# A change to a kernel

A Trainium2 kernel in Tile. Each change is traced through the code before it is run; then its result is given, and at the end why.

## The inputs

From the reference program:

~~~python
D_MODEL = 1024
BATCH = 1
SEQ = 512
DEPTH = 1
GRID_W = 64
CTX_LEN = 256
D_CONV = 1024
CONV_WIDTH = 31
N_HEADS = 8
QK_NOPE = 128
QK_ROPE = 64
V_DIM = 128
Q_LORA = 384
KV_LORA = 256
ROPE_THETA = 10000.0
Q_BLOCK = 128
ATTN_SCALE = (QK_NOPE + QK_ROPE) ** -0.5
D_FF = ((8 * D_MODEL // 3 + 255) // 256) * 256
EPS = 1e-6
_OFF_Q = 2 * D_CONV
_OFF_KV = _OFF_Q + Q_LORA
_OFF_KR = _OFF_KV + KV_LORA
_OFF_GATE = _OFF_KR + QK_ROPE
D_IN = _OFF_GATE + 2 * D_MODEL
kernel_name = "hybrid_conformer_mla_dit_block"
_first_inputs = setup_inputs
_narrow_inputs = setup_inputs
~~~

The reference program's inputs, by name, type and shape:

~~~text
x: float32 [1, 512, 1024]
c: float32 [1, 1024]
ctx: float32 [1, 256, 1024]
c_ctx: float32 [1024]
w_mod: float32 [1, 1024, 6144]
b_mod: float32 [1, 6144]
g_mix: float32 [1, 1024]
g_ffn: float32 [1, 1024]
w_in: float32 [1, 1024, 4800]
g_q: float32 [1, 384]
g_kv: float32 [1, 256]
w_uq: float32 [1, 384, 1536]
w_ukv: float32 [1, 256, 2048]
w_o_mla: float32 [1, 1024, 1024]
w_dw: float32 [1, 31, 1024]
b_dw: float32 [1, 1024]
ln_g: float32 [1, 1024]
ln_b: float32 [1, 1024]
w_pw: float32 [1, 1024, 1024]
w_out: float32 [1, 1024, 1024]
w_13: float32 [1, 1024, 5632]
w_2: float32 [1, 2816, 1024]
g_final: float32 [1024]
~~~

## The kernel

This version passes the check below. Parts that the changes do not touch are left out, as marked.

~~~python
import itertools
from contextlib import ExitStack, contextmanager
import numpy as np
import concourse.bass as bass
import concourse.tile as tile
from concourse import mybir
from concourse._compat import with_exitstack
F32 = mybir.dt.float32
F32R = mybir.dt.float32r
AF = mybir.ActivationFunctionType
ALU = mybir.AluOpType
AX = mybir.AxisListType
ET = mybir.EngineType
PSUM = bass.MemoryType.PSUM
P = 128
D = 1024
KD = D // P
S = 512
C = 256
H = 8
TAPS = 31
PAD = TAPS // 2
FF = 2816
KF = FF // P
EPS = 1e-6
WB = 512
NB0 = 2
NB1 = 7
W_BUFS = 6
MODS = (3, 3, 3)
MCOLS = (2, 4, 7)
UPAD = 544
UW = 520
HW = 258
WARM = (34,)
EARLY = 3
SCALE = (128 + 64) ** -0.5
VEC = {}
_off = 0
for _n, _w in (("cs", 16), ("b_mod", 48), ("g_mix", 8), ("g_ffn", 8), ("g_q", 3), ("g_kv", 2),
               ("b_dw", 8), ("ln_g", 8), ("ln_b", 8), ("g_final", 8)):
    VEC[_n] = (_off, _off + _w)
    _off += _w
NVEC = _off
@with_exitstack
def block_kernel(ctx: ExitStack, tc: tile.TileContext, I, out):
    nc = tc.nc
    pe, act, dve, pool, sp = nc.tensor, nc.scalar, nc.vector, nc.gpsimd, nc.sync
    cp = ctx.enter_context(tc.tile_pool(name="cp", bufs=1))
    wp = ctx.enter_context(tc.tile_pool(name="wp", bufs=3))
    ap = ctx.enter_context(tc.tile_pool(name="ap", bufs=58))
    tp = ctx.enter_context(tc.tile_pool(name="tp", bufs=3))
    sm = ctx.enter_context(tc.tile_pool(name="sm", bufs=4))
    bp = ctx.enter_context(tc.tile_pool(name="bp", bufs=4))
    pp = ctx.enter_context(tc.tile_pool(name="pp", bufs=1, space=PSUM))
    dp = ctx.enter_context(tc.tile_pool(name="dp", bufs=1, space=bass.MemoryType.DRAM))
    spill = [dp.tile([P, S], F32, name=f"spill{i}") for i in range(EARLY)]
    gate_ws = [None] * EARLY
    count = [0]
    def nm(s):
        count[0] += 1
        return f"{s}{count[0]}"
    @contextmanager
    def later(offset):
        tc.cur_priority += offset
        yield
        tc.cur_priority -= offset
    def slot(dt=F32, n=512):
        return ap.tile([P, n], dt, tag="act", name=nm("a"))
    def temp(n=512, dt=F32):
        return tp.tile([P, n], dt, tag="tmp", name=nm("t"))
    def small(n, tag="sm"):
        return sm.tile([P, n], F32, tag=f"{tag}{n}", name=nm("s"))
    def pair():
        return (bp.tile([P, 512], F32R, tag="ph", name=nm("ph"), bufs=3),
                bp.tile([P, 512], F32R, tag="pl", name=nm("pl"), bufs=3))
    def split_scaled(src, hi, lo):
        act.activation(hi, src, AF.Copy, scale=SCALE)
        dve.scalar_tensor_tensor(out=lo, in0=src, scalar=SCALE, in1=hi.bitcast(F32), op0=ALU.mult, op1=ALU.subtract)
    def split(src, hi, lo):
        act.copy(hi, src)
        dve.tensor_tensor(out=lo, in0=src, in1=hi.bitcast(F32), op=ALU.subtract)
    def load_w(src, n=1024):
        raw = wp.tile([P, n], F32, tag="wr", name=nm("wr"))
        sp.dma_start(out=raw, in_=src)
        return raw
    def w_slots(n):
        return tuple([wp.tile([P, WB], F32R, tag=t, name=nm(t), bufs=W_BUFS)[:, 0:min(WB, n - a)] for a in range(0, n, WB)]
                     for t in ("wh", "wl"))
    def wc(tiles, o, n=P):
        return tiles[o // WB][:, o % WB:o % WB + n]
    def w_hi(w, raw):
        for i, h in enumerate(w[0]):
            act.copy(h, raw[:, i * WB:i * WB + h.shape[-1]])
    def w_lo(w, raw, eng=None):
        for i, (h, l) in enumerate(zip(*w)):
            (eng or dve).tensor_tensor(out=l, in0=raw[:, i * WB:i * WB + h.shape[-1]], in1=h.bitcast(F32), op=ALU.subtract)
    def split_w(raw, n=1024, eng=None):
        w = w_slots(n)
        w_hi(w, raw)
        w_lo(w, raw, eng)
        return w
    def wtile(src, n=1024):
        return split_w(load_w(src, n), n)
    def mm3(ps, wh, wl, ah, al, first, last):
        pe.matmul(ps, lhsT=wh, rhs=ah, start=first, stop=False)
        pe.matmul(ps, lhsT=wh, rhs=al, start=False, stop=False)
        pe.matmul(ps, lhsT=wl, rhs=ah, start=False, stop=last)
    def gemm(ps, w, acts, sl=slice(None)):
        wh, wl = w
        n = len(acts)
        for k, (ah, al) in enumerate(acts):
            mm3(ps, wc(wh, k * P), wc(wl, k * P), ah[:, sl], al[:, sl], k == 0, k == n - 1)
    vec = cp.tile([P, NVEC], F32, name="vec")
    sp.dma_start(out=vec, in_=I["vec"])
    cst = cp.tile([P, 1152], F32, name="cst")
    ident, cos_t, sin_t = cst[:, 0:128], cst[:, 128:640], cst[:, 640:1152]
    stackr = cp.tile([P, 512], F32R, name="stackr")
    def v(name, i=None, n=1):
        a, b = VEC[name]
        return vec[:, a:b] if i is None else vec[:, a + i:a + i + n]
    ones = cp.tile([P, P], F32, name="ones")
    dve.memset(ones, 1.0)
    mhalf = cp.tile([P, 4], F32, name="mhalf")
    dve.memset(mhalf, -0.5)
    sc = cp.tile([P, 16], F32, name="sc")
    act.activation(sc, vec[:, 0:16], AF.Silu)
    bm1 = cp.tile([P, 16], F32, name="bm1")
    dve.tensor_scalar(out=bm1[:, 0:8], in0=v("b_mod", 8, 8), scalar1=1.0, scalar2=None, op0=ALU.add)
    dve.tensor_scalar(out=bm1[:, 8:16], in0=v("b_mod", 32, 8), scalar1=1.0, scalar2=None, op0=ALU.add)
    modc = cp.tile([P, 32], F32, name="modc")
    def rstd_cols(ps, n, nb):
        var = small(nb, "var")
        dve.tensor_scalar(out=var, in0=ps, scalar1=1.0 / n, scalar2=EPS, op0=ALU.mult, op1=ALU.add)
        r = small(nb, "rst")
        pool.tensor_tensor(out=r, in0=var, in1=mhalf[:, 0:nb], op=ALU.pow)
        return r
    def spread(r, nb, psp):
        dg = temp(nb * P)
        dve.tensor_tensor(
            out=dg.rearrange("p (b j) -> p b j", b=nb),
            in0=ident.unsqueeze(1).to_broadcast([P, nb, P]),
            in1=r.unsqueeze(2).to_broadcast([P, nb, P]), op=ALU.mult)
        bc = psp(nb * P)
        pe.matmul(bc, lhsT=ones, rhs=dg, start=True, stop=True)
        return bc
    def colsum(ps, sq, nb, first, last):
        for b in range(nb):
            pe.matmul(ps[:, b:b + 1], lhsT=sq[:, b * P:(b + 1) * P], rhs=ones[:, 0:1],
                      start=first and b == 0, stop=last and b == nb - 1)
    def ps_x(n=512):
        return pp.tile([P, 512], F32, tag="x", name=nm("px"), bufs=4)[:, 0:n]
    def ps_s():
        return pp.tile([P, 1024], F32, tag="s", name=nm("ps"), bufs=2)
    hx = [(slot(F32R), slot(F32R)) for _ in range(KD)]
    def wide():
        return bp.tile([P, 768], F32, tag="p", name=nm("p"))
    def mod_steps(c, after, acc):
        acc += [slot(), slot()]
        for kc in range(8):
            for e in range(2):
                md = wide()[:, 0:512]
                dve.tensor_copy(out=md[:, 0:1], in_=after[:, 0:1])
                sp.dma_start(out=md, in_=I["w_mod25"][c, kc, :, e * 512:e * 512 + 512])
                if kc:
                    dve.scalar_tensor_tensor(out=acc[e], in0=md, scalar=sc[:, 2 * kc:2 * kc + 1], in1=acc[e], op0=ALU.mult, op1=ALU.add)
                else:
                    dve.tensor_scalar(out=acc[e], in0=md, scalar1=sc[:, 2 * kc:2 * kc + 1], scalar2=None, op0=ALU.mult)
                yield
    def mod_chunk(c, after):
        acc = []
        pump(mod_steps(c, after, acc), 99)
        return acc
    def mod_cols(c, acc):
        ps = ps_x(8)
        for i in range(8):
            pe.matmul(ps[:, i:i + 1], lhsT=acc[i // 4][:, (i % 4) * P:(i % 4 + 1) * P], rhs=ones[:, 0:1], start=True, stop=True)
        col = modc[:, c * 8:c * 8 + 8]
        dve.tensor_tensor(out=col, in0=ps, in1=bm1[:, 8:16] if c == 2 else v("b_mod", 16 + c * 8, 8), op=ALU.add)
        if c == 0:
            dve.tensor_scalar(out=col, in0=col, scalar1=0.5, scalar2=None, op0=ALU.mult)
        elif c == 2:
            dve.tensor_tensor(out=col, in0=col, in1=v("g_ffn", 0, 8), op=ALU.mult)
    xs, mods, wq, hcs = [], [], [], []
    def md_tile():
        return bp.tile([P, 2 * UW], F32, tag="ur", name=nm("md"), bufs=4)[:, 0:D]
    def row_tile(j):
        t = bp.tile([P, 2 * UPAD], F32, tag="u", name=nm("row"), bufs=2)[:, 0:D]
        sp.dma_start(out=t, in_=I["crow"][:, j * D:j * D + D])
        return t
    def load_md(k):
        t = md_tile()
        sp.dma_start(out=t, in_=I["w_mod1"][k])
        return t
    def load_mod(k):
        t = [slot() for _ in range(2)]
        for j in range(2):
            sp.dma_start(out=t[j], in_=I["w_mod0"][k, :, 512 * j:512 * j + 512])
        mods.append((t, load_md(k)))
        t = wide()[:, 0:384]
        sp.dma_start(out=t, in_=I["w_kv"][k])
        wq.append(t)
    ab = ps_s()
    accx = [ab[:, 0:512], ab[:, 512:1024], ps_x()]
    tiny = ps_x
    def row_dot(md, row, col):
        dve.scalar_tensor_tensor(out=md, in0=md, scalar=1.0, in1=row, op0=ALU.mult, op1=ALU.mult, accum_out=col)
    mod_s = cp.tile([P, 32], F32, name="mod_s")
    def shift_dots(k):
        ps = tiny(2)
        for kc in range(8):
            pe.matmul(ps, lhsT=mods[k][0][kc // 4][:, (kc % 4) * P:(kc % 4 + 1) * P], rhs=sc[:, 2 * kc:2 * kc + 2],
                      start=kc == 0, stop=kc == 7)
        act.copy(mod_s[:, 2 * k:2 * k + 2], ps)
    def scale_dot(k):
        row_dot(mods[k][1], crow, mod_s[:, 16 + k:17 + k])
    def warm(n):
        ps = tiny(P)
        for _ in range(n):
            pe.matmul(ps, lhsT=ones, rhs=ones, start=True, stop=True)
    def shift_scale(k):
        ss = small(2, "ss")
        act.activation(ss[:, 0:1], mod_s[:, 2 * k:2 * k + 1], AF.Identity, bias=v("b_mod", k))
        dve.tensor_scalar(out=ss[:, 1:2], in0=mod_s[:, 16 + k:17 + k], scalar1=bm1[:, k:k + 1], scalar2=v("g_mix", k),
                          op0=ALU.add, op1=ALU.mult)
        return ss
    def pump(it, n):
        for _ in range(n):
            if next(it, it) is it:
                break
    kva, qa, kvac, cw = [], [], [], []
    conv, o_t = [None] * KD, [None] * H
    def mm_steps(ps, w, acts):
        wh, wl = w
        n = len(acts)
        for k, (ah, al) in enumerate(acts):
            a_, b_ = wc(wh, k * P), wc(wl, k * P)
            for i, (l, r) in enumerate(((a_, ah), (a_, al), (b_, ah))):
                pe.matmul(ps, lhsT=l, rhs=r, start=k == 0 and i == 0, stop=k == n - 1 and i == 2)
                yield
    def conv_steps(i, wg=None, wa=None):
        u = bp.tile([P, 2, UPAD], F32R, tag="u", name=nm("u"), bufs=2)
        yield u
        ps = ps_x()
        yield from mm_steps(ps, wg() if wg else wtile(I["w_in"][3 + KD + i]), hx)
        sg = temp()
        act.activation(sg, ps, AF.Tanh, scale=0.5)
        ps = ps_x()
        yield from mm_steps(ps, wa() if wa else wtile(I["w_in"][3 + i]), hx)
        pool.memset(u[:, :, 0:PAD].bitcast(F32), 0.0)
        pool.memset(u[:, :, PAD + S:].bitcast(F32), 0.0)
        dve.scalar_tensor_tensor(out=sg, in0=sg, scalar=1.0, in1=ps, op0=ALU.add, op1=ALU.mult)
        split(sg, u[:, 0, PAD:PAD + S], u[:, 1, PAD:PAD + S])
    def tap_rows(u, g):
        ur = bp.tile([P, 2, UW], F32R, tag="ur", name=nm("ur"), bufs=4)
        for s_ in range(4):
            pool.dma_start(out=ur[32 * s_:32 * s_ + 32].bitcast(F32), in_=u[32 * g:32 * g + 32, :, 8 * s_:8 * s_ + UW].bitcast(F32))
        return ur
    def tap_group(w, ur, g, parts):
        ps = ps_s()
        for q in range(2):
            dst = ps[:, q * 512:q * 512 + HW]
            for m in range(2):
                o = (2 * g + m) * P
                x = 4 * m + HW * q
                mm3(dst, wc(w[0], o), wc(w[1], o), ur[:, 0, x:x + HW], ur[:, 1, x:x + HW], m == 0, m == 1)
        e = bp.tile([P, 2 * HW], F32, tag="e", name=nm("e"), bufs=3)
        act.activation(e.rearrange("p (q n) -> p q n", q=2), ps.rearrange("p (q n) -> p q n", q=2)[:, :, 0:HW], AF.Copy, scale=0.5)
        for j in range(4):
            pool.dma_start(out=parts[j][32 * g:32 * g + 32, :], in_=e[32 * j:32 * j + 32, j:j + S])
    def tap_sum(i, parts):
        a = parts[0]
        conv[i] = a
        dve.scalar_tensor_tensor(out=a, in0=parts[1], scalar=v("b_dw", i), in1=a, op0=ALU.add, op1=ALU.add)
        for t in parts[2:]:
            dve.tensor_tensor(out=a, in0=a, in1=t, op=ALU.add)
    def evac(ps, n=512):
        h, l = slot(F32R), slot(F32R)
        split(ps, h, l)
        return h, l
    vt = {}
    def prep_v(wh, wl, g):
        tiles = []
        for j in range(3):
            ps = ps_x()
            for b in range(2):
                tb = 2 * j + b
                for k in range(2):
                    ah, al = kva[k] if tb < 4 else kvac[k]
                    o = (tb if tb < 4 else tb - 4) * P
                    dst = ps[:, b * 256:(b + 1) * 256]
                    rh, rl = wc(wh, k * 256, 256), wc(wl, k * 256, 256)
                    pe.matmul(dst, lhsT=ah[:, o:o + P], rhs=rh, start=k == 0, stop=False)
                    pe.matmul(dst, lhsT=ah[:, o:o + P], rhs=rl, start=False, stop=False)
                    pe.matmul(dst, lhsT=al[:, o:o + P], rhs=rh, start=False, stop=k == 1)
            tiles.append(evac(ps))
        vt[g] = tiles
    kt = {}
    def prep_kx(wh, wl, base):
        ps = ps_x()
        for k in range(2):
            o = base + k * P
            mm3(ps, wc(wh, o), wc(wl, o), kva[k][0], kva[k][1], k == 0, k == 1)
        return evac(ps)
    def prep_kc(wh, wl, base, h, kx):
        ps = ps_x(C)
        for k in range(2):
            o = base + k * P
            mm3(ps, wc(wh, o), wc(wl, o), kvac[k][0], kvac[k][1], k == 0, k == 1)
        kc = slot(F32R)
        split(ps, kc[:, 0:C], kc[:, C:2 * C])
        kt[h] = (kx, (kc[:, 0:C], kc[:, C:2 * C]))
    qn, qs = {}, {}
    def prep_qn(wh, wl, h):
        ps = ps_x()
        for k in range(3):
            mm3(ps, wc(wh, k * P), wc(wl, k * P), qa[k][0], qa[k][1], k == 0, k == 2)
        qn[h] = slot(F32R), slot(F32R)
        split_scaled(ps, *qn[h])
    def prep_qr(wh, wl):
        ps = ps_x()
        for k in range(3):
            o = 384 + k * P
            mm3(ps, wc(wh, o), wc(wl, o), qa[k][0], qa[k][1], k == 0, k == 2)
        return rope_split(rope_ts(ps))
    def rope_ts(ps):
        ts = []
        for tab in (cos_t, sin_t):
            t = temp()
            dve.tensor_tensor(out=t, in0=ps, in1=tab, op=ALU.mult)
            ts.append(t)
        return ts
    def rope_split(ts):
        o = []
        for t in ts:
            o.append(pair())
            split(t, *o[-1])
        return o
    def rope_sum(ps, terms, e):
        for i, hl in enumerate(terms):
            o = (2 * e + i) * P
            for j, x in enumerate(hl):
                pe.matmul(ps, lhsT=stackr[:, o:o + P], rhs=x, start=i + j == 0, stop=i + j == 2)
    def stack_q(h, terms):
        ps = ps_x()
        rope_sum(ps, terms, h % 2)
        t = slot(F32R)
        act.activation(t, ps, AF.Copy, scale=SCALE)
        dve.scalar_tensor_tensor(out=t[64:128, :], in0=ps[64:128, :], scalar=SCALE, in1=t[64:128, :].bitcast(F32),
                                 op0=ALU.mult, op1=ALU.subtract)
        qs[h] = t
    def prep(h):
        o = h % 2 * D
        n = 640 if o else D
        w = wtile(I["w_uq"][h // 2, :, o:o + n], n)
        if o:
            prep_qn(*w, h)
            kx = prep_kx(*w, n - 256)
            prep_kc(*w, n - 256, h, kx)
            return
        terms = prep_qr(*w)
        prep_qn(*w, h)
        kx = prep_kx(*w, n - 256)
        prep_kc(*w, n - 256, h, kx)
        stack_q(h, terms)
        prep_v(*wtile(I["w_uv"][h // 2], 512), h // 2)
        stack_q(h + 1, terms)
    def scores(h, qb):
        qh, ql = qn[h]
        (kxh, kxl), (kch, kcl) = kt[h]
        s = ps_s()
        q0 = qb * P
        for i, (l, rx_, rc_) in enumerate((
                (qh, kxh, kch), (qh, kxl, kcl), (ql, kxh, kch),
                (qs[h], krh, krc[:, 0:C]), (qs[h], krl, krc[:, C:2 * C]))):
            pe.matmul(s[:, 0:512], lhsT=l[:, q0:q0 + P], rhs=rx_, start=i == 0, stop=i == 4)
            pe.matmul(s[:, 512:768], lhsT=l[:, q0:q0 + P], rhs=rc_, start=i == 0, stop=i == 4)
        nmx = small(1, "nmx")
        dve.reduce_max(nmx, s[:, 0:768], axis=AX.X, negate=True)
        p = wide()
        den = small(1, "den")
        act.activation(p, s[:, 0:768], AF.Exp, bias=nmx, accum_out=den)
        r = small(1, "r")
        dve.reciprocal(r, den)
        act.activation(p, p, AF.Copy, scale=r)
        return p
    def attend(h, ps_, urs):
        g, e = h // 2, h % 2
        po = ps_x()
        w = wtile(I["w_dwx"][h])
        parts = [slot() for _ in range(4)]
        for kb in range(6):
            pt = ps_x()
            for qb in range(4):
                pe.transpose(pt[:, qb * P:(qb + 1) * P], ps_[qb][:, kb * P:(kb + 1) * P], ident)
            ph, pl = pair()
            split(pt, ph, pl)
            vh, vl = vt[g][kb // 2]
            o = (kb % 2) * 256 + e * P
            mm3(po, vh[:, o:o + P], vl[:, o:o + P], ph, pl, kb == 0, kb == 5)
            if 1 <= kb <= 4:
                tap_group(w, urs[kb - 1], kb - 1, parts)
        a = slot()
        act.copy(a, po)
        o_t[h] = a
        return parts
    def gate_steps(i):
        ps = ps_x()
        yield from mm_steps(ps, gate_ws[i], hx)
        t = slot()
        act.activation(t, ps, AF.Tanh, scale=0.5)
        pool.dma_start(out=spill[i], in_=t)
    def gate_w(i, after=None):
        raw = wp.tile([P, D], F32, tag="wr", name=nm("wr"))
        if after is not None:
            act.copy(raw[:, 0:1], after[:, 0:1])
        sp.dma_start(out=raw, in_=I["w_in"][i])
        return split_w(raw)
    def gate(i, after=None, w=None):
        w = w or gate_w(i, after)
        ps = ps_x()
        gemm(ps, w, hx)
        t = slot()
        act.activation(t, ps, AF.Tanh, scale=0.5)
        return t
    sg_mla = [None] * KD
    def gate_mla(i, after=None, w=None):
        sg_mla[i] = gate(19 + KD + i, after, w)
    with tc.manual_schedule(engines={ET.PE, ET.DVE, ET.Activation, ET.Pool, ET.SP}):
        for k in range(KD):
            t = slot()
            sp.dma_start(out=t, in_=I["xT"][:, k, :])
            xs.append(t)
        crow = row_tile(0)
        sp.dma_start(out=ident, in_=I["cst"][:, 0:128])
        for k in range(4):
            load_mod(k)
        ssq = slot()
        for k in range(KD):
            sq = ssq if k == 0 else temp()
            act.activation(sq, xs[k], AF.Square)
            if k:
                dve.tensor_tensor(out=ssq, in0=ssq, in1=sq, op=ALU.add)
        act.activation(crow, crow, AF.Silu)
        warm(WARM[0])
        st = tiny(4)
# ... lines 447 to 455 left out
        for k in range(KD):
# ... lines 457 to 459 left out
            if k == 4:
                WS = [(I["w_qa"][j], D) for j in range(3)] + [(I["w_in"][3 + o], D) for o in (KD, 0, KD + 1, 1)]
                WS += [(I["w_in"][19 + KD - EARLY + i], D) for i in range(EARLY)] + [(I["w_in"][1], D), (I["w_in"][2], D)]
                WS += [(I["w_uq"][0, :, 0:D], D), (I["w_in"][0], D), (I["w_uv"][0], 512)]
                raws, ws, loaded = [load_w(*w_) for w_ in WS[:3]], [], [3]
                sp.dma_start(out=cst[:, 128:1152], in_=I["cst"][:, 128:1152])
                ccrow = row_tile(1)
                mats = slot()
                sp.dma_start(out=mats, in_=I["cst"][:, 1152:1664])
                cs = [slot() for _ in range(4)]
                for j in range(4):
                    sp.dma_start(out=cs[j], in_=I["ctxT"][:, j, :])
                ctxs = [cs[i // 2][:, (i % 2) * C:(i % 2) * C + C] for i in range(KD)]
            hh, hl = hx[k]
            t = temp()
            dve.scalar_tensor_tensor(out=t, in0=xs[k], scalar=ss[:, 1:2], in1=rx if k else bc, op0=ALU.mult, op1=ALU.mult)
            act.activation(hh, t, AF.Identity, bias=ss[:, 0:1])
            if k == 0:
# ... lines 478 to 498 left out
            if k == KD - 1:
                ws.append(split_w(raws.pop(0)))
                raws.append(load_w(*WS[3]))
                loaded[0] = 4
        def squares(srcs, n):
            o = []
            for p_ in srcs:
                sq = slot(n=n)
                act.activation(sq, p_, AF.Square)
                o.append(sq)
            return o
        def added(o):
            for sq in o[1:]:
                dve.tensor_tensor(out=o[0], in0=o[0], in1=sq, op=ALU.add)
            return o[0]
        def diag(r, n):
            dg = slot(n=n)
            dve.tensor_tensor(
                out=dg.rearrange("p (b j) -> p b j", b=n // P),
                in0=ident.unsqueeze(1).to_broadcast([P, n // P, P]),
                in1=r.unsqueeze(2).to_broadcast([P, n // P, P]), op=ALU.mult)
            return dg
        def bcast(dg, n):
            bc = tiny(n)
            pe.matmul(bc, lhsT=ones, rhs=dg, start=True, stop=True)
            o = slot(n=n)
            act.copy(o, bc)
            return o
        def latent_t(srcs, g, bc, dst, n):
            ts = []
            for i, s_ in enumerate(srcs):
                t = slot(n=n)
                dve.scalar_tensor_tensor(out=t, in0=s_, scalar=v(g, i), in1=bc, op0=ALU.mult, op1=ALU.mult)
                act.copy(dst[i][0], t)
                ts.append(t)
            return ts
        def latent_lo(ts, dst):
            for i, t in enumerate(ts):
                dve.tensor_tensor(out=dst[i][1], in0=t, in1=dst[i][0].bitcast(F32), op=ALU.subtract)
# ... lines 538 to 542 left out
        for _ in range(2):
            h_ = slot(F32R)
            kvac.append((h_[:, 0:C], h_[:, C:2 * C]))
        def fill():
            for j in range(3):
                yield from mm_steps(accq[j], ws[j], hx)
            for i in range(2):
                it = conv_steps(i, lambda: ws[3 + 2 * i], lambda: ws[4 + 2 * i])
                us.append(next(it))
                yield from it
            for i in range(EARLY):
                gate_ws[i] = ws[7 + i]
                yield from gate_steps(i)
        def nxt_w(n=1):
            for _ in range(n):
                ws.append(split_w(raws.pop(0), WS[len(ws)][1]))
                if loaded[0] < len(WS):
                    raws.append(load_w(*WS[loaded[0]]))
                    loaded[0] += 1
        def dot():
            k = len(done)
            done.append(k)
            row_dot(mds[k], ccrow, mod_s[:, 24 + k:25 + k])
            if k + 4 < KD:
                mds.append(load_md(k + 4))
        done, us = [], []
        F = fill()
# ... lines 570 to 573 left out
        kq = added(squares(accx[0:2], S))
        pump(F, 9)
        colsum(st_kv, kq, 4, True, True)
        r_kv = rstd_cols(st_kv, 256, 4)
# ... lines 578 to 580 left out
        dg_kv = diag(r_kv, S)
        pump(F, 14)
        bc_kv = bcast(dg_kv, S)
        act.copy(stackr, mats)
        pump(F, 9)
        qq = squares(accq[0:1], S)
        rope_sum(accx[2], tk, 0)
# ... lines 588 to 591 left out
        dve.tensor_tensor(out=krl, in0=accx[2], in1=krh.bitcast(F32), op=ALU.subtract)
        pump(F, 18)
        qq += squares(accq[1:2], S)
        dve.tensor_tensor(out=qq[0], in0=qq[0], in1=qq[1], op=ALU.add)
# ... lines 596 to 598 left out
        dot()
        pump(F, 23)
        qq += squares(accq[2:3], S)
        q2 = slot()
# ... lines 603 to 605 left out
        dot()
        pump(F, 6)
        for i, sq in enumerate(cq):
            colsum(st_c, sq, 2, i == 0, i == KD - 1)
        r_c = rstd_cols(st_c, D, 2)
        dg_c = diag(r_c, C)
        pump(F, 4)
        colsum(st_q, qq[0], 4, True, True)
        r_q = rstd_cols(st_q, 384, 4)
        dot()
        dg_q = diag(r_q, S)
        pump(F, 14)
        bc_q = bcast(dg_q, S)
        tq = latent_t([accq[0], accq[1], q2], "g_q", bc_q, qa, S)
        nxt_w()
        latent_lo(tq, qa)
        dot()
        pump(F, 10)
        rc = bcast(dg_c, C)
        dot()
# ... lines 626 to 628 left out
        dot()
        pump(F, 14)
        ssc = cp.tile([P, 16], F32, name="ssc")
        dve.tensor_tensor(out=ssc[:, 0:8], in0=mod_s[:, 0:16].rearrange("p (k e) -> p k e", e=2)[:, :, 1], in1=v("b_mod", 0, 8), op=ALU.add)
        dve.tensor_tensor(out=ssc[:, 8:16], in0=mod_s[:, 24:32], in1=bm1[:, 0:8], op=ALU.add)
        dve.tensor_tensor(out=ssc[:, 8:16], in0=ssc[:, 8:16], in1=v("g_mix", 0, 8), op=ALU.mult)
        nxt_w()
        pump(F, 24)
        ts = []
        for k in range(KD + 1):
            if k < KD:
                t = temp(C)
                dve.scalar_tensor_tensor(out=t, in0=ctxs[k], scalar=ssc[:, 8 + k:9 + k], in1=rc, op0=ALU.mult, op1=ALU.mult)
                hc = slot(F32R)
                hcs.append((hc[:, 0:C], hc[:, C:2 * C]))
                act.activation(hcs[k][0], t, AF.Identity, bias=ssc[:, k:k + 1])
                ts.append(t)
            if k:
                dve.scalar_tensor_tensor(out=hcs[k - 1][1], in0=ts[k - 1], scalar=ssc[:, k - 1:k], in1=hcs[k - 1][0].bitcast(F32),
# ... lines 648 to 650 left out
            if k:
                pump(F, 6)
        nxt_w()
        pump(F, 12)
        nxt_w()
        pump(F, 12)
        pkv = ps_x()
        gemm(pkv[:, 0:C], ws[10], hcs)
        pump(F, 12)
        gemm(pkv[:, C:2 * C], ws[11], hcs)
        kq = squares([pkv[:, 0:C], pkv[:, C:2 * C]], C)
        nxt_w()
        wu = ws[12]
        kq = added(kq)
        pump(F, 99)
        colsum(st_c2, kq, 2, True, True)
        r_c2 = rstd_cols(st_c2, 256, 2)
        terms = prep_qr(*wu)
        dg_c = diag(r_c2, C)
        nxt_w()
        prep_qn(*wu, 0)
        bc_c = bcast(dg_c, C)
        pkr = ps_x(C)
        gemm(pkr, ws[13], hcs)
        latent_lo(latent_t([pkv[:, 0:C], pkv[:, C:2 * C]], "g_kv", bc_c, kvac, C), kvac)
        nxt_w()
        split(pkr, krc[:, 0:C], krc[:, C:2 * C])
        stack_q(0, terms)
        kx = prep_kx(*wu, 768)
        stack_q(1, terms)
        prep_kc(*wu, 768, 0, kx)
        prep_v(*ws[14], 0)
    parts = None
    for h in range(H):
        urs = [tap_rows(us[h], g) for g in range(4)]
        pr = [scores(h, qb) for qb in range(2)]
        if h < 6:
            it = conv_steps(h + 2)
            us.append(next(it))
            pump(it, 24)
        pr += [scores(h, qb) for qb in range(2, 4)]
        if h < 6:
            pump(it, 99)
        if parts:
            tap_sum(h - 1, parts)
        if h + 1 < H:
            prep(h + 1)
        if h == 6:
            gate_mla(0, o_t[4])
        if h == 7:
            gate_mla(1, o_t[5])
            gate_mla(2, o_t[5])
        parts = attend(h, pr, urs)
    tap_sum(7, parts)
    for i in range(3, KD):
        gate_mla(i, o_t[6])
    if True:
        maccs = [[], [], []]
        mods_it = itertools.chain(*(mod_steps(i, o_t[7], maccs[i]) for i in range(3)))
        tot = slot()
        for i in range(1, KD):
            dve.tensor_tensor(out=tot, in0=conv[0] if i == 1 else tot, in1=conv[i], op=ALU.add)
        sg_conv = [gate(19 + i, o_t[6]) for i in range(2)]
        mean = ps_x()
        pe.matmul(mean, lhsT=ones, rhs=tot, start=True, stop=True)
        ssq = slot()
        for i in range(KD):
            dve.scalar_tensor_tensor(out=conv[i], in0=mean, scalar=-1.0 / D, in1=conv[i], op0=ALU.mult, op1=ALU.add)
            sq = temp() if i else ssq
            act.activation(sq, conv[i], AF.Square)
            if i:
                dve.tensor_tensor(out=ssq, in0=ssq, in1=sq, op=ALU.add)
        for i in range(2, 7 - EARLY):
            sg_conv.append(gate(19 + i, o_t[6]))
            pump(mods_it, MODS[0])
        st = ps_x(4)
        colsum(st, ssq, 4, True, True)
        sg_conv.append(gate(19 + 7 - EARLY, o_t[6]))
        for i in range(EARLY):
            t = slot()
            act.copy(t[:, 0:1], o_t[6][:, 0:1])
            sp.dma_start(out=t, in_=spill[i])
            sg_conv.append(t)
        oa = []
        for h in range(H):
            a, b = slot(F32R), slot(F32R)
            split(o_t[h], a, b)
            oa.append((a, b))
        bc = spread(rstd_cols(st, D, 4), 4, ps_x)
        yc = []
        for i in range(KD):
            dve.tensor_tensor(out=conv[i], in0=conv[i], in1=bc, op=ALU.mult)
            t = temp()
            act.activation(t, conv[i], AF.Silu, bias=v("ln_b", i), scale=v("ln_g", i))
            a, b = slot(F32R), slot(F32R)
            split(t, a, b)
            yc.append((a, b))
        m1 = []
        for i in range(KD):
            w = wtile(I["w_o"][i])
            ps = ps_x()
            gemm(ps, w, oa)
            dve.scalar_tensor_tensor(out=sg_mla[i], in0=sg_mla[i], scalar=1.0, in1=ps, op0=ALU.add, op1=ALU.mult)
            m1.append(sg_mla[i])
            pump(mods_it, MODS[1])
        mg = []
        for i in range(KD):
            w = wtile(I["w_pw"][i])
            ps = ps_x()
            gemm(ps, w, yc)
            t = sg_conv[i]
            dve.scalar_tensor_tensor(out=t, in0=t, scalar=1.0, in1=ps, op0=ALU.add, op1=ALU.mult)
            dve.tensor_tensor(out=t, in0=t, in1=m1[i], op=ALU.add)
            a, b = slot(F32R), slot(F32R)
            split(t, a, b)
            mg.append((a, b))
            pump(mods_it, MODS[2])
            if i in MCOLS:
                mod_cols(MCOLS.index(i), maccs[MCOLS.index(i)])
        HALF = (slice(0, 256), slice(256, 512))
# ... lines 771 to 773 left out
        def out_tile(i, ps, sl, hf):
            dve.scalar_tensor_tensor(out=x2[i][:, sl], in0=ps, scalar=modc[:, i:i + 1], in1=x2[i][:, sl], op0=ALU.mult, op1=ALU.add)
            for q in hf:
                sq = temp(256)
                act.activation(sq, x2[i][:, HALF[q]], AF.Square)
                if i == 0:
                    dve.tensor_copy(out=ssqs[q], in_=sq)
                else:
                    dve.tensor_tensor(out=ssqs[q], in0=ssqs[q], in1=sq, op=ALU.add)
        for i in range(KD):
            t = slot() if i < 5 else bp.tile([P, 2 * UW], F32, tag="ur", name=nm("x2"), bufs=4)[:, 0:S]
            act.copy(t[:, 0:1], m1[0][:, 0:1])
            sp.dma_start(out=t, in_=I["xT"][:, i, :])
            x2.append(t)
        for i in range(5):
            ps = ps_x()
            gemm(ps, wtile(I["w_out"][i]), mg)
            out_tile(i, ps, slice(0, 512), (0, 1))
        wo = {i: wtile(I["w_out"][i]) for i in (5, 6, 7)}
        hx2 = [(slot(F32R), slot(F32R)) for _ in range(KD)]
        gt = []
        def glu(pa, pb):
            a = temp()
            act.activation(a, pa, AF.Silu)
            t = temp()
            dve.tensor_tensor(out=t, in0=pb, in1=a, op=ALU.mult)
            h, l = pair() if len(gt) >= KF - 3 else (slot(F32R), slot(F32R))
            split(t, h, l)
            gt.append((h, l))
        def half(i, q, hooks={}):
            ps = ps_x(256)
            wh, wl = wo[i]
            for k in range(KD):
                if k in hooks:
                    hooks[k]()
                mm3(ps, wc(wh, k * P), wc(wl, k * P), mg[k][0][:, HALF[q]], mg[k][1][:, HALF[q]], k == 0, k == KD - 1)
            return ps
        def half_out(i, q, ps):
            sl = HALF[q]
            dve.scalar_tensor_tensor(out=x2[i][:, sl], in0=ps, scalar=modc[:, i:i + 1], in1=x2[i][:, sl], op0=ALU.mult, op1=ALU.add)
            sq = temp(256)
            act.activation(sq, x2[i][:, sl], AF.Square)
            if i < 7:
                dve.tensor_tensor(out=ssqs[q], in0=ssqs[q], in1=sq, op=ALU.add)
            return sq
        st, bcs, dgs, sq7 = [None, None], [None, None], [None, None], [None, None]
        def n_part(q):
            st[q] = ps_x(2)
            colsum(st[q], ssqs[q], 2, True, False)
        def n_sum(q):
            colsum(st[q], sq7[q], 2, False, True)
        def n_diag(q, r):
            dgs[q] = temp(256)
            dve.tensor_tensor(
                out=dgs[q].rearrange("p (b j) -> p b j", b=2),
                in0=ident.unsqueeze(1).to_broadcast([P, 2, P]),
                in1=r.unsqueeze(2).to_broadcast([P, 2, P]), op=ALU.mult)
        def n_bcast(q):
            bcs[q] = ps_x(256)
            pe.matmul(bcs[q], lhsT=ones, rhs=dgs[q], start=True, stop=True)
        pend = []
        def n_lo():
            if pend:
                q, k, t = pend.pop()
                hh, hl = hx2[k]
                dve.scalar_tensor_tensor(out=hl[:, HALF[q]], in0=t, scalar=modc[:, 8 + k:9 + k], in1=hh[:, HALF[q]].bitcast(F32),
                                         op0=ALU.add, op1=ALU.subtract)
        def n_hx(q, *ks):
            sl = HALF[q]
            for k in ks:
                t = temp(256)
                dve.scalar_tensor_tensor(out=t, in0=x2[k][:, sl], scalar=modc[:, 16 + k:17 + k], in1=bcs[q], op0=ALU.mult, op1=ALU.mult)
                act.activation(hx2[k][0][:, sl], t, AF.Identity, bias=modc[:, 8 + k:9 + k])
                n_lo()
                pend.append((q, k, t))
        def mm_half(ps, w, k, q):
            mm3(ps[:, HALF[q]], wc(w[0], k * P), wc(w[1], k * P), hx2[k][0][:, HALF[q]], hx2[k][1][:, HALF[q]], k == 0, k == KD - 1)
# ... lines 851 to 912 left out
        PARTS = ((0, 8), (8, 16), (16, 22))
        def ff_tile(i, ps, sl, hf):
            dve.scalar_tensor_tensor(out=x2[i][:, sl], in0=ps, scalar=modc[:, 24 + i:25 + i], in1=x2[i][:, sl], op0=ALU.mult, op1=ALU.add)
            for q in hf:
                sq = temp(256)
                act.activation(sq, x2[i][:, HALF[q]], AF.Square)
                if i == 0:
                    dve.tensor_copy(out=ssqs[q], in_=sq)
                else:
                    dve.tensor_tensor(out=ssqs[q], in0=ssqs[q], in1=sq, op=ALU.add)
        def w_2(i):
            return [wtile(I["w_2"][i, :, a * P:b * P], (b - a) * P) for a, b in PARTS]
        def w2_gemm(ps, ws, sl, hooks={}):
            for (a, b), (wh, wl) in zip(PARTS, ws):
                for k in range(a, b):
                    if k in hooks:
                        hooks[k]()
                    o = (k - a) * P
                    mm3(ps, wc(wh, o), wc(wl, o), gt[k][0][:, sl], gt[k][1][:, sl], k == 0, k == KF - 1)
# ... lines 932 to 936 left out
        i = KD - 1
        st, dg, xg = [None, None], [None, None], [slot() for _ in range(KD)]
        def f_part(q):
            st[q] = ps_x(2)
            colsum(st[q], ssqs[q], 2, True, False)
        def f_sum(q, sq):
            colsum(st[q], sq, 2, False, True)
            r = rstd_cols(st[q], D, 2)
            dg[q] = temp(256)
            dve.tensor_tensor(
                out=dg[q].rearrange("p (b j) -> p b j", b=2),
                in0=ident.unsqueeze(1).to_broadcast([P, 2, P]),
                in1=r.unsqueeze(2).to_broadcast([P, 2, P]), op=ALU.mult)
        def f_out(q):
            sl = HALF[q]
            bc = ps_x(256)
            pe.matmul(bc, lhsT=ones, rhs=dg[q], start=True, stop=True)
            for k in range(0, KD, 2):
                t = slot()
                for e in range(2):
                    dve.tensor_tensor(out=t[:, HALF[e]], in0=xg[k + e][:, sl], in1=bc, op=ALU.mult)
                if k < KD - 2:
                    sp.dma_start(out=out[k:k + 2, :, sl].rearrange("k p s -> p k s"), in_=t.rearrange("p (k s) -> p k s", k=2))
                else:
                    for e in range(2):
                        sp.dma_start(out=out[k + e, :, sl], in_=t[:, HALF[e]])
        def f_tile(ps, q):
            sl = HALF[q]
            dve.scalar_tensor_tensor(out=x2[i][:, sl], in0=ps, scalar=modc[:, 24 + i:25 + i], in1=x2[i][:, sl], op0=ALU.mult, op1=ALU.add)
            sq = temp(256)
            act.activation(sq, x2[i][:, sl], AF.Square)
            act.activation(xg[i][:, sl], x2[i][:, sl], AF.Copy, scale=v("g_final", i))
            return sq
        with tc.manual_schedule(engines={ET.PE, ET.DVE, ET.Activation, ET.Pool}):
# ... lines 971 to 973 left out
            for k in range(KD - 1):
                act.activation(xg[k], x2[k], AF.Copy, scale=v("g_final", k))
            ps = ps_x(256)
            w2_gemm(ps, ws, HALF[1], {1: lambda: f_part(0), 4: lambda: f_sum(0, sq), 11: lambda: f_out(0), 18: lambda: f_part(1)})
            f_sum(1, f_tile(ps, 1))
            f_out(1)
def _rope_consts():
    f32 = np.float32
    t = np.arange(S)
    inv = (f32(10000.0) ** (-np.arange(0, 32, 2, dtype=f32) / f32(32))).astype(f32)
    tab = np.zeros((P, 1664), f32)
    for r in range(P):
        pos = (t // 64 if r % 64 < 32 else t % 64).astype(f32)
        ang = (pos * inv[r % 16]).astype(f32)
        tab[r, 128:640] = np.cos(ang)
        tab[r, 640:1152] = np.sin(ang) if r % 32 < 16 else -np.sin(ang)
    tab[:, 0:128] = np.eye(P, dtype=f32)
    i = np.arange(P)
    for e in range(2):
        src = 64 * e + i % 64
        for j, row in enumerate((src, src ^ 16)):
            tab[row, 1152 + (2 * e + j) * P + i] = 1.0
    return tab
def _cols(a):
    a = np.asarray(a).reshape(-1, P)
    return a.T
def _tiles(w):
    k, n = w.shape
    return np.ascontiguousarray(w.reshape(k // P, P, n // P, P).transpose(2, 1, 0, 3)).reshape(n // P, P, k)
def _layout(i):
    i = {n: np.asarray(a) for n, a in i.items()}
    w_in = i["w_in"][0]
    a, g, q, kv, kr, gc, gm = np.split(w_in, [1024, 2048, 2432, 2688, 2752, 3776], axis=1)
    w_kv = np.concatenate([kv, kr, kr], axis=1)
    uq = i["w_uq"][0].reshape(3, P, 4, 2, 192)
    ukv = i["w_ukv"][0].reshape(2, P, H, 2, P)
    qn = uq[..., :P].transpose(3, 2, 1, 0, 4).reshape(2, 4, P, 384)
    qr = uq[..., P:].transpose(2, 1, 0, 3, 4).reshape(4, P, 384)
    uk = ukv[:, :, :, 0].transpose(2, 1, 0, 3).reshape(4, 2, P, 256)
    mod = i["w_mod"][0].reshape(KD, P, 6, KD, P)
    o = {
        "xT": i["x"][0].T.reshape(KD, P, S).transpose(1, 0, 2),
        "ctxT": i["ctx"][0].T.reshape(4, 2, P, C).transpose(2, 0, 1, 3).reshape(P, 4, 2 * C),
        "cst": _rope_consts(),
        "vec": np.concatenate([
            np.stack([_cols(i["c"]), _cols(i["c_ctx"])], axis=2).reshape(P, 16), _cols(i["b_mod"]), _cols(i["g_mix"]), _cols(i["g_ffn"]),
            _cols(i["g_q"]), _cols(i["g_kv"]), _cols(i["b_dw"]), _cols(i["ln_g"]), _cols(i["ln_b"]),
            _cols(i["g_final"])], axis=1),
        "w_dwx": _tap_blocks(i["w_dw"][0]),
        "w_mod0": mod[:, :, 0].transpose(2, 1, 0, 3).reshape(KD, P, D),
        "w_mod1": i["w_mod"][0][:, D:2 * D].T.reshape(KD, P, D),
        "crow": np.broadcast_to(np.concatenate([i["c"].reshape(D), i["c_ctx"].reshape(D)]), (P, 2 * D)),
        "w_mod25": mod[:, :, 2:6].transpose(2, 0, 1, 3, 4).reshape(4, KD, P, D),
        "w_kv": w_kv.reshape(KD, P, 384), "w_qa": _tiles(q),
        "w_in": _tiles(np.concatenate([kr, kr, kv, a, g, gc, gm], axis=1)),
        "w_uq": np.concatenate([qn[0], qr, uk[:, 0], qn[1], uk[:, 1]], axis=2),
        "w_uv": ukv[:, :, :, 1].reshape(2, P, 4, 256).transpose(2, 1, 0, 3).reshape(4, P, 512),
        "w_o": _tiles(i["w_o_mla"][0]),
        "w_pw": _tiles(i["w_pw"][0]),
        "w_out": _tiles(i["w_out"][0]),
        "w_13": _tiles(i["w_13"][0]),
        "w_2": _tiles(i["w_2"][0]),
    }
    return {n: np.ascontiguousarray(x) for n, x in o.items()}
def _tap_blocks(w):
    pad = np.zeros((32, D), np.float32)
    pad[:TAPS] = w
    pad = pad.reshape(4, 2, 4, KD, 4, 32)
    o = np.zeros((KD, 4, 32, 4, 2, 4, 32), np.float32)
    for c in range(32):
        o[:, :, c, :, :, :, c] = pad[..., c].transpose(3, 0, 4, 1, 2)
    return o.reshape(KD, P, D)
SHAPES = {
    "xT": (P, KD, S), "ctxT": (P, 4, 2 * C), "cst": (P, 1664), "vec": (P, NVEC),
    "w_dwx": (KD, P, D), "w_mod0": (KD, P, D), "w_mod1": (KD, P, D), "crow": (P, 2 * D), "w_mod25": (4, KD, P, D), "w_kv": (KD, P, 384), "w_qa": (3, P, D), "w_in": (35, P, D),
    "w_uq": (4, P, 1664), "w_uv": (4, P, 512), "w_o": (KD, P, D), "w_pw": (KD, P, D), "w_out": (KD, P, D),
    "w_13": (2 * KF, P, D), "w_2": (KD, P, FF),
}
def program():
    import concourse.bacc as bacc
    nc = bacc.Bacc("TRN2", target_bir_lowering=False, num_devices=1, dynamic_dma_scratch_size=2048)
    ins = {n: nc.dram_tensor(f"in_{n}_dram", s, F32, kind="ExternalInput").ap() for n, s in SHAPES.items()}
    out = nc.dram_tensor("out_0_dram", (KD, P, S), F32, kind="ExternalOutput").ap()
    with tile.TileContext(nc) as tc:
        block_kernel(tc, ins, out)
    return nc
def kernel(**inputs):
    from concourse.bass_utils import run_bass_kernel_spmd
    arrays = {f"in_{n}_dram": a for n, a in _layout(inputs).items()}
    r = run_bass_kernel_spmd(program(), [arrays], core_ids=[0])
    got = r.results[0]["out_0_dram"]
    return np.ascontiguousarray(got.reshape(D, S).T).reshape(1, S, D)
~~~

## The check

Each version is built for the chip and then run in the instruction-level simulator with its race detector on. The run must end, and the outputs must be finite and agree with the reference within bounds. A version can fail by a data race, a semaphore race, a deadlock, NaN or inf, wrong values, a read of memory that it has not written, or a refusal by the build. The simulator fills memory that was never written with NaN and refuses most reads of bytes that still belong to an earlier tile. Tile gives a tile its slot at its first write; tiles of one tag take their slots in the order in which the code first writes them, while other ready work may be reordered; a deadlock over slots is found when the kernel is built.

## Change 1, to the kernel above

~~~diff
--- before.py
+++ after.py
@@ -34,6 +34,9 @@
 HW = 258
 WARM = (34,)
 EARLY = 3
+DV = (0, 2, 5)
+STAPS, PTAPS, KTAPS = 1, 2, 1
+GATES = {4: (0,), 6: (1,), 7: (2, 3)}
 SCALE = (128 + 64) ** -0.5
 VEC = {}
 _off = 0
@@ -112,7 +115,9 @@
         for k, (ah, al) in enumerate(acts):
             mm3(ps, wc(wh, k * P), wc(wl, k * P), ah[:, sl], al[:, sl], k == 0, k == n - 1)
     vec = cp.tile([P, NVEC], F32, name="vec")
+    wd = cp.tile([P, len(DV), 32], F32, name="wd")
     sp.dma_start(out=vec, in_=I["vec"])
+    sp.dma_start(out=wd, in_=I["w_dwc"])
     cst = cp.tile([P, 1152], F32, name="cst")
     ident, cos_t, sin_t = cst[:, 0:128], cst[:, 128:640], cst[:, 640:1152]
     stackr = cp.tile([P, 512], F32R, name="stackr")
@@ -184,8 +189,10 @@
     xs, mods, wq, hcs = [], [], [], []
     def md_tile():
         return bp.tile([P, 2 * UW], F32, tag="ur", name=nm("md"), bufs=4)[:, 0:D]
+    def pads(tag):
+        return bp.tile([P, 2, UPAD], F32R, tag=tag, name=nm(tag), bufs=1)
     def row_tile(j):
-        t = bp.tile([P, 2 * UPAD], F32, tag="u", name=nm("row"), bufs=2)[:, 0:D]
+        t = pads(("u", "y")[j]).bitcast(F32).rearrange("p a b -> p (a b)")[:, 0:D]
         sp.dma_start(out=t, in_=I["crow"][:, j * D:j * D + D])
         return t
     def load_md(k):
@@ -239,7 +246,13 @@
                 pe.matmul(ps, lhsT=l, rhs=r, start=k == 0 and i == 0, stop=k == n - 1 and i == 2)
                 yield
     def conv_steps(i, wg=None, wa=None):
-        u = bp.tile([P, 2, UPAD], F32R, tag="u", name=nm("u"), bufs=2)
+        if i in DV:
+            n = DV.index(i)
+            if n == 0:
+                ys.append(pads("y").bitcast(F32))
+            u = ys[0][:, n % 2]
+        else:
+            u = pads("u")
         yield u
         ps = ps_x()
         yield from mm_steps(ps, wg() if wg else wtile(I["w_in"][3 + KD + i]), hx)
@@ -247,10 +260,34 @@
         act.activation(sg, ps, AF.Tanh, scale=0.5)
         ps = ps_x()
         yield from mm_steps(ps, wa() if wa else wtile(I["w_in"][3 + i]), hx)
+        if i in DV:
+            if DV.index(i) < 2:
+                pool.memset(u[:, 0:PAD], 0.0)
+                pool.memset(u[:, PAD + S:], 0.0)
+            dve.scalar_tensor_tensor(out=sg, in0=sg, scalar=1.0, in1=ps, op0=ALU.add, op1=ALU.mult)
+            act.activation(u[:, PAD:PAD + S], sg, AF.Copy, scale=0.5)
+            line.append(dve_taps(i, u))
+            return
         pool.memset(u[:, :, 0:PAD].bitcast(F32), 0.0)
         pool.memset(u[:, :, PAD + S:].bitcast(F32), 0.0)
         dve.scalar_tensor_tensor(out=sg, in0=sg, scalar=1.0, in1=ps, op0=ALU.add, op1=ALU.mult)
         split(sg, u[:, 0, PAD:PAD + S], u[:, 1, PAD:PAD + S])
+    ys, line = [], []
+    def dve_taps(i, u):
+        n = DV.index(i)
+        a = slot()
+        conv[i] = a
+        for t in range(TAPS):
+            w = wd[:, n, t:t + 1]
+            if t == 0:
+                dve.tensor_scalar(out=a, in0=u[:, 0:S], scalar1=w, scalar2=v("b_dw", i), op0=ALU.mult, op1=ALU.add)
+            else:
+                dve.scalar_tensor_tensor(out=a, in0=u[:, t:t + S], scalar=w, in1=a, op0=ALU.mult, op1=ALU.add)
+            yield
+    def taps(n):
+        for _ in range(n):
+            while line and next(line[0], line) is line:
+                line.pop(0)
     def tap_rows(u, g):
         ur = bp.tile([P, 2, UW], F32R, tag="ur", name=nm("ur"), bufs=4)
         for s_ in range(4):
@@ -264,7 +301,7 @@
                 o = (2 * g + m) * P
                 x = 4 * m + HW * q
                 mm3(dst, wc(w[0], o), wc(w[1], o), ur[:, 0, x:x + HW], ur[:, 1, x:x + HW], m == 0, m == 1)
-        e = bp.tile([P, 2 * HW], F32, tag="e", name=nm("e"), bufs=3)
+        e = bp.tile([P, 2 * HW], F32, tag="e", name=nm("e"), bufs=2)
         act.activation(e.rearrange("p (q n) -> p q n", q=2), ps.rearrange("p (q n) -> p q n", q=2)[:, :, 0:HW], AF.Copy, scale=0.5)
         for j in range(4):
             pool.dma_start(out=parts[j][32 * g:32 * g + 32, :], in_=e[32 * j:32 * j + 32, j:j + S])
@@ -384,11 +421,12 @@
         dve.reciprocal(r, den)
         act.activation(p, p, AF.Copy, scale=r)
         return p
-    def attend(h, ps_, urs):
+    def attend(h, ps_, i, urs):
         g, e = h // 2, h % 2
         po = ps_x()
-        w = wtile(I["w_dwx"][h])
-        parts = [slot() for _ in range(4)]
+        if urs:
+            w = wtile(I["w_dwx"][i])
+            parts = [slot() for _ in range(4)]
         for kb in range(6):
             pt = ps_x()
             for qb in range(4):
@@ -398,12 +436,13 @@
             vh, vl = vt[g][kb // 2]
             o = (kb % 2) * 256 + e * P
             mm3(po, vh[:, o:o + P], vl[:, o:o + P], ph, pl, kb == 0, kb == 5)
-            if 1 <= kb <= 4:
+            if urs and 1 <= kb <= 4:
                 tap_group(w, urs[kb - 1], kb - 1, parts)
+            taps(KTAPS)
         a = slot()
         act.copy(a, po)
         o_t[h] = a
-        return parts
+        return (i, parts) if urs else None
     def gate_steps(i):
         ps = ps_x()
         yield from mm_steps(ps, gate_ws[i], hx)
@@ -680,29 +719,33 @@
         stack_q(1, terms)
         prep_kc(*wu, 768, 0, kx)
         prep_v(*ws[14], 0)
-    parts = None
+    parts, wait = None, None
+    cur = (1, us[1])
     for h in range(H):
-        urs = [tap_rows(us[h], g) for g in range(4)]
-        pr = [scores(h, qb) for qb in range(2)]
-        if h < 6:
-            it = conv_steps(h + 2)
-            us.append(next(it))
-            pump(it, 24)
-        pr += [scores(h, qb) for qb in range(2, 4)]
-        if h < 6:
-            pump(it, 99)
+        i, u = cur or (None, None)
+        urs = [tap_rows(u, g) for g in range(4)] if cur else None
+        pr = []
+        it = conv_steps(h + 2) if h < 6 else iter(())
+        u = next(it, None)
+        cur = (h + 2, u) if h < 6 and h + 2 not in DV else None
+        for qb in range(4):
+            pr.append(scores(h, qb))
+            taps(STAPS)
+            if qb == 1:
+                pump(it, 24)
+        pump(it, 99)
         if parts:
-            tap_sum(h - 1, parts)
+            tap_sum(*parts)
         if h + 1 < H:
             prep(h + 1)
-        if h == 6:
-            gate_mla(0, o_t[4])
-        if h == 7:
-            gate_mla(1, o_t[5])
-            gate_mla(2, o_t[5])
-        parts = attend(h, pr, urs)
-    tap_sum(7, parts)
-    for i in range(3, KD):
+            taps(PTAPS)
+        for j in GATES.get(h, ()):
+            gate_mla(j, o_t[max(h - 2, 0)] if h > 1 else None)
+        parts = attend(h, pr, i, urs)
+    if parts:
+        tap_sum(*parts)
+    taps(99)
+    for i in range(sum(len(g) for g in GATES.values()), KD):
         gate_mla(i, o_t[6])
     if True:
         maccs = [[], [], []]
@@ -1020,6 +1063,7 @@
             _cols(i["g_q"]), _cols(i["g_kv"]), _cols(i["b_dw"]), _cols(i["ln_g"]), _cols(i["ln_b"]),
             _cols(i["g_final"])], axis=1),
         "w_dwx": _tap_blocks(i["w_dw"][0]),
+        "w_dwc": np.pad(i["w_dw"][0].reshape(TAPS, KD, P)[:, list(DV)].transpose(2, 1, 0), ((0, 0), (0, 0), (0, 1))),
         "w_mod0": mod[:, :, 0].transpose(2, 1, 0, 3).reshape(KD, P, D),
         "w_mod1": i["w_mod"][0][:, D:2 * D].T.reshape(KD, P, D),
         "crow": np.broadcast_to(np.concatenate([i["c"].reshape(D), i["c_ctx"].reshape(D)]), (P, 2 * D)),
@@ -1045,7 +1089,7 @@
     return o.reshape(KD, P, D)
 SHAPES = {
     "xT": (P, KD, S), "ctxT": (P, 4, 2 * C), "cst": (P, 1664), "vec": (P, NVEC),
-    "w_dwx": (KD, P, D), "w_mod0": (KD, P, D), "w_mod1": (KD, P, D), "crow": (P, 2 * D), "w_mod25": (4, KD, P, D), "w_kv": (KD, P, 384), "w_qa": (3, P, D), "w_in": (35, P, D),
+    "w_dwx": (KD, P, D), "w_dwc": (P, len(DV), 32), "w_mod0": (KD, P, D), "w_mod1": (KD, P, D), "crow": (P, 2 * D), "w_mod25": (4, KD, P, D), "w_kv": (KD, P, 384), "w_qa": (3, P, D), "w_in": (35, P, D),
     "w_uq": (4, P, 1664), "w_uv": (4, P, 512), "w_o": (KD, P, D), "w_pw": (KD, P, D), "w_out": (KD, P, D),
     "w_13": (2 * KF, P, D), "w_2": (KD, P, FF),
 }
~~~

### Trace

1. The diff, hunk by hunk.
- Constants: `DV = (0, 2, 5)`, `STAPS, PTAPS, KTAPS = 1, 2, 1`, `GATES`.
- New tile `wd` [128, 3, 32] in `cp`, loaded by `sp` from `I["w_dwc"]`.
- `pads(tag)`: [128, 2, 544] F32R with `bufs=1`. `row_tile(0)` takes tag "u" and `row_tile(1)` takes tag "y". The old tag "u" had 2 slots.
- `conv_steps`: tiles in `DV` write one half of the single tile `ys[0]`, chosen by `n % 2`. Other tiles use `pads("u")`.
- `dve_taps` and `taps`: 31 VectorE steps per DV tile, queued in `line`.
- Tag "e": `bufs` goes from 3 to 2.
- `attend` takes a conv index `i`, skips the tap groups when `urs` is None, and calls `taps(1)` per `kb`.
- Head loop: `cur`, calls to `taps`, gates taken from `GATES`, a final `taps(99)`.
- `_layout` and `SHAPES` gain `w_dwc`.

2. `wd`. `w_dw[0].reshape(31, 8, 128)[:, [0,2,5]].transpose(2,1,0)` has shape (128, 3, 31) and is padded to (128, 3, 32), matching `SHAPES`. `wd[:, n, t:t+1]` is an fp32 [128,1] pointer scalar. In the first tap both pointer scalars, `w` and `v("b_dw", i)`, are fp32 and start at partition 0. The DMA fills all of `wd` before any read.

3. The arithmetic. Old path: `u` holds (tanh+1)·a, the factor 0.5 is applied when `e` is evacuated, and the bias is added in `tap_sum`. New path: `act.activation(u[:, PAD:PAD + S], sg, AF.Copy, scale=0.5)` applies the 0.5 first, and tap 0 adds the bias. Tap t reads `u[:, t:t + 512]`, at most column 541 of 544. The memsets cover 0:15 and 527:544, and the activation covers 15:527. For tile 5 (n=2) the memsets are skipped and half 0 is reused within the same tile `ys[0]`, whose pads tile 0 zeroed. No unwritten byte is read.

4. Is every conv tile processed? `cur` for the next head is (h+2) unless that index is in DV.
- h=0: `urs` from tile 1; conv 2 goes to "y" half 1; `cur` becomes None.
- h=1: no `urs`; conv 3 goes to "u".
- h=2: `urs` from tile 3; conv 4.
- h=3: `urs` from tile 4; conv 5 goes to "y" half 0; `cur` becomes None.
- h=4: no `urs`; conv 6.
- h=5: `urs` from tile 6; conv 7.
- h=6: `urs` from tile 7. h=7: none.

TensorE handles tiles 1, 3, 4, 6, 7 and VectorE handles 0, 2, 5. `tap_sum(*parts)` runs in the head after each TensorE tile. `parts` is None after h=7, so nothing is summed twice. Gates 0 to 3 come from `GATES` and 4 to 7 from `range(4, KD)`.

5. Does tile 5 overwrite half 0 while the taps of tile 0 are still untraced? `pump(F, 99)` in the prologue must have passed the two conv tiles, so tile 0's generator is in `line` at h=0. Each `taps` count advances one yield: when a generator is exhausted it is popped and the `while` advances the next one.
- Per head: 4 + 2 + 6 = 12 taps, and 10 for h=7.
- Cumulative after h=0: 12. After h=1: 24.
- h=2: the scores bring it to 28, the prep to 30, and `kb=0` issues tap 31 of tile 0. `kb=1..5` issue 5 taps of tile 2.

The activation of tile 5 is traced in `pump(it, 99)` of h=3, after the last read of half 0. It is a write after read on one tile, which Tile orders with a semaphore.

Continuing: tile 2 stands at 17 after h=3 and 29 after h=4, and finishes in h=5. Tile 5 has 10 after h=5, 22 after h=6, and finishes inside h=7. All `conv[i]` are set before `tot`.

6. Tag "u" with one slot: can a wait form a cycle? The sequence is `crow`, then tiles 1, 3, 4, 6, 7.
- `crow` is last read by `scale_dot` in the k loop (call site left out). That precedes the `fill` that writes tile 1.
- Tile 4's first write is the Pool memset in h=2. It needs tile 3 released, whose last readers are the `tap_rows` DMAs at the head of h=2.
- Those DMAs need four "ur" slots, freed by the tap groups of `attend(0)`, which was traced earlier.
- Tiles 7 after 6 (h=5) and 6 after 4 follow the same pattern: every reader is traced before the memset.

No cycle forms.

7. Tag "y" with one slot, inside `manual_schedule`. Tile 0's first write, `pool.memset(u[:, 0:PAD], 0.0)`, needs `ccrow` released, which means after all eight `dot()` calls. If that memset were traced before the last `dot`, is anything circular?
- Position of the memset: it follows 72 + 48 = 120 yields and is traced on pump step 121.
- Visible pumps before the last `dot()`: 9+14+9+18+23+6+4+14+10 = 107, plus whatever the left-out lines 570–573, 578–580, 588–591, 596–598, 603–605 and 626–628 add. These are not guessed at.
- In the old code tag "u" had two slots in the order `crow`, `ccrow`, u0, u1. There u0 took `crow`'s slot and only u1 waited for `ccrow`. The change swaps this, so u0 now waits for `ccrow`.

8. The risk in step 7, followed through. Suppose the hidden pumps add 14 or more before the last `dot`. Then the Pool memset and the ScalarE copy into `u` stand ahead of that `dot` in trace order.
- The `dot` is on VectorE. It needs `mds[k]`, loaded by `sp` into "ur" slots freed by earlier dots.
- The VectorE step in `conv_steps`, `scalar_tensor_tensor(out=sg, ...)`, touches only `sg` and `ps`, so it does not wait on "y".
- A cycle needs a VectorE instruction placed between the memset and the last `dot` that depends on later Pool or ScalarE work. The candidates include `latent_lo`, `w_lo` and `diag`.
- The visible pumps space these as follows. `accq[2]` is squared after the 23-pump, where 72 steps are needed against 73 visible. Earlier, `accq[0]` is squared at 32 visible and `accq[1]` at 50 (48 needed).

The visible counts alone already meet the thresholds with margins of 1 and 2, which points to few hidden pumps there. With 107 at the last `dot`, the following `pump(F, 14)` reaches 121, the step that traces the memset, just after the last `dot`. On the printed lines the order is safe. A large pump in lines 626–628 would endanger it.

9. Space. "u" (2×4352 B) becomes "u" plus "y" (4352 B each), the same total. `wd` adds 384 B per partition. "e" frees 2080 B. The net change is a reduction.

10. Tag "e" with 2 slots. Each `e` is written by ScalarE and read by four Pool DMAs into `parts`, traced straight afterwards. The third `e` waits only on those earlier DMAs.

11. "act" slots (58).
- A DV accumulator is taken at its first tap, for tiles 0 and 5 earlier than before, and lives past the head loop. `conv[0]` formerly came from `parts[0]` in `attend(0)`, so the timing is similar.
- Heads 1, 4 and 7 no longer take four `parts`.
- Gate 0 moves to h=4, one extra slot early. Gate 3 moves into h=7, which has no `parts` of its own, though tile 7's are summed there before the gates.
- The peak cannot be formed exactly because of the left-out lines. The visible change is about one slot either way.

12. Operand legality. `ys[0]` and the row tiles are F32 views of F32R tiles and no matmul reads them. The row DMA on `sp` is F32 to F32, so there is no cast on HWDGE. The rearrange `p a b -> p (a b)` is contiguous. The chained taps read and write `a` in place, and Tile supplies those dependencies. `f_out` is untouched.

13. Weighing. No fault is certain. The riskiest new access is tile 5's write into `ys[0][:, 0]`, closed by tap 31 of tile 0 being traced in `attend(2)`. The remaining risks are a slot deadlock on "y" (step 8) or on "act" (step 11). The forecast is a pass.

Verdict before the run: it passes the check (chance of passing: 66 in 100).

### Result

The version deadlocked.

~~~text
DeadlockException: Deadlock detected!
Tile a849_3674 (needed by I-3676, InstTensorTensor from kernel.py::85) is waiting for a slot of tag 'act' of pool 'ap' (bufs=58); all of that tag's slots are held by a10_106, a11_107, a12_108, a133_560, a134_561, a135_562, a136_563, a137_564, a138_565, a139_566, a13_109, a140_567, a141_568, a142_569, a143_570, a144_571, a145_572, a146_573, a147_574, a14_110, a15_111, a16_112, a1_97, a2_98, a338_1429, a386_1625, a3_99, a416_1783, a4_100, a506_2167, a564_2405, a576_2453, a595_2564, a5_101, a659_2837, a660_2838, a662_2854, a663_2855, a665_2871, a666_2872, a675_2896, a6_102, a705_3054, a759_3300,  [cut]
Tile px868_3732 (needed by I-3733, InstMatmult from kernel.py::433) is waiting for a slot of tag 'x' of pool 'pp' (bufs=4); all of that tag's slots are held by px847_3660, px850_3677, px853_3694, px855_3704.
Tile e882_3821 (needed by I-3822, InstActivation from kernel.py::305) is waiting for a slot of tag 'e' of pool 'bp' (bufs=2); all of that tag's slots are held by e872_3757, e877_3789.
Tile ps896_3895 (needed by I-3896, InstMatmult from kernel.py::413) is waiting for a slot of tag 's' of pool 'pp' (bufs=2); all of that tag's slots are held by ps881_3808, ps886_3840.
If the tiles on a line above must be live at the same time, raise bufs= for their tag or give some of them another tag.
  line 1107, in kernel: r = run_bass_kernel_spmd(program(), [arrays], core_ids=[0])
  line 1101, in program: with tile.TileContext(nc) as tc:
~~~

## Trying a fix

`a849` is the low half of `prep_v`'s second `evac`, in `prep(6)` at h=5. The holder list is cut. Step 11 undercounts: 31 long-lived tiles (likely split), 12 of two `vt` groups, 7 for heads 6 and 7, five sums and five `o_t` make 60; gate 0 and `conv[5]`, whose first tap is call 63, make 62. Four tiles lack slots, so `px847`, `px850`, `px853` and `po` (`px855`) fill "x"; `px868`, kb=1's transpose, waits, and no old `vt` tile is freed. `GATES` and the tap rate set it off. The repair tried here removes both extras until `parts` have slots: removing one leaves 59 once `vt[2]` is free, with both "e" and both "s" slots held. More `bufs` would cost 2048 bytes each in a nearly full SBUF.

~~~diff
--- before.py
+++ after.py
@@ -36,6 +36,6 @@
 EARLY = 3
 DV = (0, 2, 5)
-STAPS, PTAPS, KTAPS = 1, 2, 1
-GATES = {4: (0,), 6: (1,), 7: (2, 3)}
+STAPS, PTAPS, KTAPS = 1, 1, 1
+GATES = {6: (0, 1), 7: (2, 3)}
 SCALE = (128 + 64) ** -0.5
 VEC = {}
~~~

Eleven calls a head put call 63 at kb=2 of h=5, after the first writes of `parts`. The demand in `prep(6)` returns to 60, so kb=1 has an "x" slot and frees two tiles. All `parts` then fit exactly in 58; `conv[5]` and `o_t[5]` wait for later releases. Tile 0 still finishes in `attend(2)`, before tile 5's write, and `taps(99)` drains the rest. The risk is the exact fit with two "e" slots, or an uncounted tile in the left-out lines. Chance of passing: 80 in 100.

The patched version passed the check.

The run confirms that the slot cycle is gone; the patched version was not run on a chip. The patch cures it, giving up gate 0's place in h=4 and one `taps` call per `prep`. Moving the gate alone already lets `a849` be written, so removing both extras may be more than is needed. "(likely split)" is there because some of the 31 long-lived tiles are allocated in left-out lines and the holder list is cut; the exact fit is untested.

## Why change 1 failed

The rule is Tile's: a slot frees only after its tile's last access, so a stalled evacuation also keeps its PSUM tile. Before the change, `prep(6)` held neither a gate nor a VectorE accumulator while both `vt` groups were live. `prep_v` then stalled late enough that `attend(5)` kept an "x" slot for its transposes and could free the old group.

On a chip. The build stops while the instructions are being ordered, so no program exists and nothing reaches a chip.

The trace in hindsight. Step 11 named the right tag but closed with "The peak cannot be formed exactly" and "about one slot either way". It assumed slack in the tag.

Gate 0 is held from h=4 until the loop that loads `x2`, which still reads its tile as `m1[0]`. By step 5's own count, tile 5's accumulator starts at the third `taps(STAPS)` of h=5. The old code took `conv[5]` only in `attend(5)`, so "the timing is similar", argued from `conv[0]`, does not carry over.

The uses of `kva`, `qa`, `kvac`, `krh`, `krl` and `krc` are printed, so a count of 62 against 58 could be formed, short only of any tile that the left-out lines keep live. No step asked whether evacuations stalled on "act" fill the "x" slots that `attend` needs. Step 11 also omitted gate 1's move from h=7 to h=6. Step 10 stopped at the Pool DMAs that free "e"; it did not ask whether their destinations, `parts`, could get "act" slots.

The "y" risk of step 8 is absent from the message, and the patched version passes with that code unchanged.

To carry over. When a change moves the first write of a long-lived tile earlier in a tag with fixed `bufs`, count the live tiles at the loop trip where old and new generations overlap. Then check whether the work that frees the next slot needs another tag's slot held by a producer that is itself waiting.
